# A change to a kernel

A Trainium2 kernel in Tile. Each change is traced through the code before it is run; then its result is given, and at the end why.

## The inputs

From the reference program:

~~~python
D_MODEL = 1024
BATCH = 1
SEQ = 512
DEPTH = 2
GRID_W = 64
CTX_LEN = 256
HEAD_DIM = 64
ROPE_BASE = 10000.0
EPS = 1e-6
NEG_INF = -1e30
Q_BLOCK = 128
MLA_HEADS = 8
MLA_NOPE = 64
MLA_ROPE = 32
MLA_V = 64
MLA_Q_RANK = 256
MLA_KV_RANK = 128
MLA_IN = MLA_Q_RANK + MLA_KV_RANK + MLA_ROPE
NA_HEADS = 8
NA_KR_MAX = 8
NA_KC = 16
NA_CB = 16
NA_KB = 2 * NA_KC
SWA_HEADS = 16
SWA_KV_HEADS = 2
SWA_WINDOW = 128
SWA_BLOCK = 128
D_FF = (-(-8 * D_MODEL // 3) + 255) // 256 * 256
EVEN_IN = MLA_IN + 3 * NA_HEADS * HEAD_DIM
EVEN_OUT = MLA_HEADS * MLA_V + NA_HEADS * HEAD_DIM
ODD_IN = (SWA_HEADS + 2 * SWA_KV_HEADS) * HEAD_DIM
ODD_OUT = SWA_HEADS * HEAD_DIM
N_EVEN = (DEPTH + 1) // 2
N_ODD = DEPTH // 2
kernel_name = 'hybrid_mla_natten_swa_dit'
_drawn_inputs = setup_inputs
def setup_inputs(seed: int = 0) -> dict:
    key = jax.random.key(seed)
    ks = jax.random.split(key, 20)
    nrm = jax.random.normal
    f32 = jnp.float32
    return {
        'x': nrm(ks[0], (BATCH, SEQ, D_MODEL), f32),
        'c': nrm(ks[1], (BATCH, D_MODEL), f32),
        'ctx': nrm(ks[2], (BATCH, CTX_LEN, D_MODEL), f32),
        'c_ctx': nrm(ks[3], (D_MODEL,), f32),
        'mod_w': nrm(ks[4], (DEPTH, D_MODEL, 6 * D_MODEL), f32) * (0.5 * D_MODEL ** -0.5),
        'mod_b': nrm(ks[5], (DEPTH, 6 * D_MODEL), f32) * 0.02,
        'even_w_in': nrm(ks[6], (N_EVEN, D_MODEL, EVEN_IN), f32) * D_MODEL ** -0.5,
        'mla_q_norm': 1.0 + 0.02 * nrm(ks[7], (N_EVEN, MLA_Q_RANK), f32),
        'mla_kv_norm': 1.0 + 0.02 * nrm(ks[8], (N_EVEN, MLA_KV_RANK), f32),
        'mla_w_q_up': nrm(ks[9], (N_EVEN, MLA_Q_RANK, MLA_HEADS * (MLA_NOPE + MLA_ROPE)), f32) * MLA_Q_RANK ** -0.5,
        'mla_w_uk': nrm(ks[10], (N_EVEN, MLA_HEADS, MLA_KV_RANK, MLA_NOPE), f32) * MLA_NOPE ** -0.5,
        'mla_w_uv': nrm(ks[11], (N_EVEN, MLA_HEADS, MLA_KV_RANK, MLA_V), f32) * MLA_KV_RANK ** -0.5,
        'na_rel_bias': 0.2 * nrm(ks[12], (N_EVEN, NA_HEADS, 2 * NA_KR_MAX - 1, 2 * NA_KC - 1), f32),
        'even_w_out': nrm(ks[13], (N_EVEN, EVEN_OUT, D_MODEL), f32) * EVEN_OUT ** -0.5,
        'odd_w_in': nrm(ks[14], (N_ODD, D_MODEL, ODD_IN), f32) * D_MODEL ** -0.5,
        'swa_sinks': nrm(ks[15], (N_ODD, SWA_HEADS), f32),
        'odd_w_out': nrm(ks[16], (N_ODD, ODD_OUT, D_MODEL), f32) * ODD_OUT ** -0.5,
        'ffn_w_gate_up': nrm(ks[17], (DEPTH, D_MODEL, 2 * D_FF), f32) * D_MODEL ** -0.5,
        'ffn_w_down': nrm(ks[18], (DEPTH, D_FF, D_MODEL), f32) * D_FF ** -0.5,
        'final_norm': 1.0 + 0.02 * nrm(ks[19], (D_MODEL,), f32),
    }
def setup_inputs(seed=0):
    import zlib
    import numpy as np
    out = dict(_drawn_inputs(seed))
    spreads = {}
    factors = {'mla_q_norm': 8.0,
     'mla_kv_norm': 8.0,
     'na_rel_bias': 8.0,
     'swa_sinks': 28.791,
     'final_norm': 8.108}
    for name, (base, spread) in spreads.items():
        noise = np.random.default_rng([zlib.crc32(name.encode()), seed]).standard_normal(out[name].shape)
        drawn = base * np.exp(spread * noise) if base else spread * noise
        out[name] = jnp.asarray(drawn.astype(out[name].dtype))
    for name, factor in factors.items():
        out[name] = (out[name] * factor).astype(out[name].dtype)
    return out
~~~

## The kernel

This version passes the check below.

~~~python
from collections import deque
from contextlib import ExitStack
import numpy as np
import concourse.bass as bass
from concourse import mybir
from concourse._compat import with_exitstack
F32 = mybir.dt.float32
F32R = mybir.dt.float32r
AF = mybir.ActivationFunctionType
ALU = mybir.AluOpType
AX = mybir.AxisListType
P = 128
D = 1024
KT = D // P
NL = 512
NX = 256
NT = NL + NX
GW = 64
CB = 16
NBLK = 4
EPS = 1e-6
BIG = -1e30
NFF = 22
CHUNKS = ((0, 6), (6, 6), (12, 5), (17, 5))
MLA_SCALE = 96.0 ** -0.5
LOWEST = -3.0e38
LATS = slice(0, NL)
CTXS = slice(NL, NT)
BUFS = dict(b=27, raw=4, st=12, wr=3, wh=3, wl=3, p=5, ph=4, pl=4, sm=12, nb=3)
PBUFS = dict(s=3, t=2, o=1, d=2)
LAG = 1
BG = ((0, 0.5, 1, 2, 0), 4, 2)
STEPS = ((3, 5, 4, 5), 2, 2)
HALVES = (slice(0, 256), slice(256, 512))
SWAP8 = [(i // 16) * 16 + (i % 16 + 8) % 16 for i in range(32)]
SWAP16 = [(i + 16) % 32 for i in range(32)]
def span(n):
    return max(0, n - 1), min(NBLK, n + 2)
@with_exitstack
def hybrid_kernel(ctx: ExitStack, tc, I, out):
    nc = tc.nc
    sb = ctx.enter_context(tc.tile_pool(name="sb", bufs=1))
    ps = ctx.enter_context(tc.tile_pool(name="ps", bufs=1, space=bass.MemoryType.PSUM))
    dr = ctx.enter_context(tc.tile_pool(name="dr", bufs=1, space=bass.MemoryType.DRAM))
    count = [0]
    def T(tag, shape, dt=F32):
        count[0] += 1
        return sb.tile(shape, dt, tag=tag, name=f"{tag}_{count[0]}", bufs=BUFS.get(tag, 1))
    def B(dt=F32, tag="b"):
        return T(tag, [P, NT], dt)
    def PS(tag):
        count[0] += 1
        return ps.tile([P, 512], F32, tag=tag, name=f"ps{tag}_{count[0]}", bufs=PBUFS[tag])
    ring = [0]
    def PG():
        ring[0] += 1
        return PS("stsdtsd"[ring[0] % 7])
    def dma(o, i):
        return nc.sync.dma_start(f(o), f(i))
    V, S, G, PE = nc.vector, nc.scalar, nc.gpsimd, nc.tensor
    def f(ap):
        return ap.bitcast(F32) if ap.dtype == F32R else ap
    def const(name, shape, dt=F32):
        t = T(name if dt is F32 else "nb", shape, F32)
        dma(t, I[name])
        if dt is F32:
            return t
        r = T(name + "_r", shape, dt)
        S.copy(r, t)
        return r
    cond = T("cond", [P, 2, D])
    for v in range(2):
        G.dma_start(cond[:, v, :], I["cond"][v].partition_broadcast(P))
    X = [B() for _ in range(KT)]
    for k in range(KT):
        dma(X[k][:, LATS], I["xc"][k, :, LATS])
    modb = const("modb", [P, 96])
    ident_r = const("ident", [P, P], F32R)
    ident = f(ident_r)
    eps = T("eps", [P, 1])
    V.memset(eps, EPS)
    ones = T("ones", [P, P])
    V.memset(ones, 1.0)
    zeros = T("zeros", [P, 1])
    G.memset(zeros, 0.0)
    for v in range(2):
        S.activation(cond[:, v, :], cond[:, v, :], AF.Silu)
    raw, MOD = {}, {}
    def mod_tile(l, comp, m, vecs):
        w = T("wr", [P, D])
        dma(w, I["mod_w"][l * 48 + comp * 8 + m])
        for v in vecs:
            if m == 0:
                raw[l, comp, v] = T("raw", [P, 8]), T(f"mod{l}{comp}{v}", [P, 8])
            r, t = (x[:, m : m + 1] for x in raw[l, comp, v])
            junk = T("pl", [P, D], mybir.dt.bfloat16)
            V.tensor_tensor_reduce(out=junk, in0=w, in1=cond[:, v, :], op0=ALU.mult, op1=ALU.add, scale=1.0, scalar=0.0,
                                   accum_out=r)
            at = l * 48 + comp * 8 + m
            V.scalar_tensor_tensor(t, r, 1.0 if comp in (1, 4) else 0.0, modb[:, at : at + 1],
                                   op0=ALU.add, op1=ALU.add)
            MOD[l, comp, v, m] = t
            yield
    def all_mods():
        for comp in (2, 4, 3, 5):
            for m in range(KT):
                yield from mod_tile(0, comp, m, (0, 1))
        for comp in (1, 0):
            for m in range(KT):
                yield from mod_tile(1, comp, m, (0, 1))
        for comp in (2, 4, 3, 5):
            for m in range(KT):
                yield from mod_tile(1, comp, m, (0,))
    mods = all_mods()
    def bg(n=1):
        for _ in range(n):
            next(mods, None)
    def need(l, comp):
        while (l, comp, 0 if l else 1, KT - 1) not in MOD:
            bg()
    def load_w(src, kt, m, eng=None):
        r = T("wr", [P, kt * m])
        dma(r, src)
        h = T("wh", [P, kt, m], F32R)
        hf = h.rearrange("p k m -> p (k m)")
        S.copy(hf, r)
        lo = T("wl", [P, kt, m], F32R)
        (eng or V).tensor_tensor(lo.rearrange("p k m -> p (k m)"), r, f(hf), op=ALU.subtract)
        return h, lo
    def mm3(outs, w, mov, first=True, last=True):
        wh, wl = w
        n = len(mov)
        for o, c in outs:
            for k, (mh, ml) in enumerate(mov):
                PE.matmul(o, wh[:, k], mh[:, c], start=first and k == 0, stop=False)
                PE.matmul(o, wh[:, k], ml[:, c], start=False, stop=False)
                PE.matmul(o, wl[:, k], mh[:, c], start=False, stop=last and k == n - 1)
    def banks(cols, get, rows=P):
        return [(get()[:rows, : c.stop - c.start], c) for c in cols]
    def PQ():
        return PS("d")
    outs = [0, None]
    def PO():
        outs[0] += 1
        return outs[1][:, HALVES[outs[0] % 2]]
    def split(src, eng=None, dst=None):
        p, n = src.shape
        h, lo = dst or (B(F32R), B(F32R))
        S.copy(h[:p, :n], src)
        (eng or V).tensor_tensor(lo[:p, :n], src, f(h[:p, :n]), op=ALU.subtract)
        return h, lo
    def rstd(srcs, nfeat, c, r, get=PQ, tag="p"):
        n = c.stop - c.start
        acc = B(tag=tag)
        S.activation(acc[:, :n], srcs[0][:, c], AF.Square)
        for s in srcs[1:]:
            t = B(tag=tag)
            S.activation(t[:, :n], s[:, c], AF.Square)
            V.tensor_tensor(acc[:, :n], acc[:, :n], t[:, :n], op=ALU.add)
        m, d = n // P, get()
        col, diag = T("sm", [P, 6, 2]), B(tag=tag)
        col = col.rearrange("p a b -> p (a b)")[:, :m]
        for i in range(m):
            PE.matmul(d[:, i : i + 1], acc[:, i * P : (i + 1) * P], ones[:, :1], start=True, stop=True)
        S.activation(col, d[:, :m], AF.Sqrt, bias=eps, scale=1.0 / nfeat)
        V.reciprocal(col, col)
        V.tensor_tensor(diag[:, :n].rearrange("p (a b) -> p a b", b=P), ident.unsqueeze(1).to_broadcast([P, m, P]),
                        col.unsqueeze(2).to_broadcast([P, m, P]), op=ALU.mult)
        for i in range(0, n, 512):
            w = min(512, n - i)
            d = get()
            PE.matmul(d[:, :w], ones, diag[:, i : i + w], start=True, stop=True)
            S.copy(r[:, c.start + i : c.start + i + w], d[:, :w])
    def modulate(dst, src, k, r, l, comp, v, c):
        t = B(tag="p")
        h, lo = dst
        sc, sh = MOD[l, comp + 1, v, k], MOD[l, comp, v, k]
        V.scalar_tensor_tensor(t[:, c], src[:, c], sc, r[:, c], op0=ALU.mult, op1=ALU.mult)
        S.activation(h[:, c], t[:, c], AF.Identity, bias=sh, scale=1.0)
        V.scalar_tensor_tensor(lo[:, c], t[:, c], sh, f(h[:, c]), op0=ALU.add, op1=ALU.subtract)
    def normed(src, l, comp, streams, get):
        r = B()
        res = [(B(F32R), B(F32R)) for _ in range(KT)]
        for c, v in streams:
            rstd(src, D, c, r, get)
            for k in range(KT):
                modulate(res[k], src[k], k, r, l, comp, v, c)
        return res
    def rope(dst, src, tabs, swap, scale=1.0, tag="b"):
        p = src.shape[0]
        x, y = B(tag=tag), B(tag=tag)
        S.activation(x[:p, LATS], src, AF.Copy, scale=scale)
        V.stream_shuffle(y[:p, LATS], x[:p, LATS], mask=swap)
        G.tensor_tensor(x[:p, LATS], x[:p, LATS], tabs[:p, 0, :], op=ALU.mult)
        G.tensor_tensor(y[:p, LATS], y[:p, LATS], tabs[:p, 1, :], op=ALU.mult)
        G.tensor_tensor(dst, x[:p, LATS], y[:p, LATS], op=ALU.add)
    def put_v(v, kt, src):
        n = src.shape[1]
        d = v[:, kt * P : (kt + n) * P].rearrange("p (t x) -> p t x", x=P)
        S.copy(d[:, :, :64], src)
        V.tensor_tensor(d[:, :, 64:], src, f(d[:, :, :64]), op=ALU.subtract)
    def finish_pair(po, dn, nq):
        rc, hl = T("sm", [P, 6, 2]), T("sm", [P, 6, 4], F32R)
        h, lo = (hl.rearrange("p q (s x) -> p q s x", x=2)[:, :nq, :, x] for x in range(2))
        V.reciprocal(rc[:, :nq], dn[:, :nq])
        V.tensor_copy(h, rc[:, :nq])
        V.tensor_tensor(lo, rc[:, :nq], f(h), op=ALU.subtract)
        rows = B(F32R, "p")
        for q0, n in ((0, 4), (4, 2))[: 1 if nq == 4 else 2]:
            c = slice(q0 * P, (q0 + n) * P)
            d = PS("t")
            for i in range(n):
                PE.matmul(d[:4, i * P : (i + 1) * P], hl[:, q0 + i, :], ident_r, start=True, stop=True)
            S.copy(rows[:4, c], d[:4, : n * P])
            d = PS("t")
            PE.matmul(d[:, : n * P], sel, rows[:4, c], start=True, stop=True)
            V.tensor_tensor(po[:, c], po[:, c], d[:, : n * P], op=ALU.mult)
    def turned(blocks):
        n = len(blocks) * P
        o = PS("t")
        for i, b in enumerate(blocks):
            PE.transpose(o[:, i * P : (i + 1) * P], b, ident)
        h, lo = T("ph", [P, 512], F32R), T("pl", [P, 512], F32R)
        S.copy(h[:, :n], o[:, :n])
        V.tensor_tensor(lo[:, :n], o[:, :n], f(h[:, :n]), op=ALU.subtract)
        return h, lo
    def weighted(o, v, ps_qk, qtiles):
        kts = sorted({kt for _, kt in ps_qk}, key=lambda kt: (kt < 4, kt))
        qtiles = list(qtiles)
        units, cur = [], []
        for kt in kts:
            qs = [q for q in qtiles if (q, kt) in ps_qk]
            if len(cur) + len(qs) > 4:
                units.append(cur)
                cur = []
            cur += [(kt, q) for q in qs]
        units.append(cur)
        for u in units:
            h, lo = turned([ps_qk[q, kt] for kt, q in u])
            i = 0
            while i < len(u):
                kt = u[i][0]
                n = sum(1 for x in u if x[0] == kt)
                c = slice((u[i][1] - qtiles[0]) * P, (u[i][1] - qtiles[0] + n) * P)
                w = v[:, kt * P : (kt + 1) * P]
                PE.matmul(o[:, c], w, h[:, i * P : (i + n) * P], start=kt == kts[0], stop=False)
                PE.matmul(o[:, c], w, lo[:, i * P : (i + n) * P], start=False, stop=kt == kts[-1])
                i += n
    def gather_out(side, o, dst):
        n = dst.shape[1]
        t = T("pl", [P, 512])
        a, b = 64 * side, 64 - 64 * side
        S.copy(t[a : a + 64, :n], o[b : b + 64, :n])
        V.tensor_tensor(dst[a : a + 64], o[a : a + 64, :n], t[a : a + 64, :n], op=ALU.add)
    def exps(p, c, nm, dn):
        S.activation(p[:, c], p[:, c], AF.Exp, bias=nm, scale=-1.0, accum_out=dn)
    def take(p, c, s, bias, start, nm):
        V.tensor_tensor_reduce(out=p[:, c], in0=s, in1=bias, op0=ALU.add, op1=ALU.min, scale=-1.0, scalar=start,
                               accum_out=nm)
    def latent_job(qs, side, scores, v, reach, bias, start, dn, mx, dst):
        sc = PS("s")
        for i, n in enumerate(qs):
            scores(sc[:, i * NX : (i + 1) * NX], n, CTXS)
        blocks = {}
        for i, n in enumerate(qs):
            a, z = reach(n)
            w = (z - a) * P
            s = PS("s")[:, :w]
            scores(s, n, slice(a * P, z * P))
            p = B(tag="p")
            take(p, slice(w, w + NX), sc[:, i * NX : (i + 1) * NX], zeros.to_broadcast([P, NX]), start, mx(n))
            take(p, slice(0, w), s, bias(n), mx(n), mx(n))
            exps(p, slice(0, w + NX), mx(n), dn(n))
            for j, kt in enumerate([*range(a, z), 4, 5]):
                blocks[n, kt] = p[:, j * P : (j + 1) * P]
        yield
        o = PO()
        weighted(o, v, blocks, qs)
        gather_out(side, o, dst)
    def context_job(side, scores, v, dn, mx, dst):
        sc = PS("s")
        p = B(tag="p")
        blocks = {}
        for i in range(2):
            c = slice(i * NX, (i + 1) * NX)
            scores(sc[:, c], 4 + i, CTXS)
            take(p, c, sc[:, c], zeros.to_broadcast([P, NX]), -LOWEST, mx(4 + i))
            exps(p, c, mx(4 + i), dn(4 + i))
            for j in range(2):
                blocks[i, 4 + j] = p[:, i * NX + j * P : i * NX + (j + 1) * P]
        yield
        o = PO()
        weighted(o, v, blocks, [0, 1])
        gather_out(side, o, dst)
    def head(side, scores, v, reach, bias, start, sums, mins, po, ctx_q, then=None):
        def dn(q):
            return sums[:, q, side : side + 1]
        def mx(q):
            return mins[:, q, side : side + 1]
        def last(job):
            yield from job
            if then:
                beside(then)
        if ctx_q:
            yield context_job(side, scores, v, dn, mx, po[:, CTXS])
        for half in range(2):
            qs = (2 * half, 2 * half + 1)
            job = latent_job(qs, side, scores, v, reach, bias, start, dn, mx, po[:, HALVES[half]])
            yield last(job) if half else job
    side_work = deque()
    def step(n=1):
        for _ in range(n):
            while side_work:
                try:
                    next(side_work[0])
                    break
                except StopIteration:
                    side_work.popleft()
    def drain(gen=None):
        while side_work and (gen is None or gen in side_work):
            step()
    rate, len_jobs = [(0, 0)], [1]
    def attend(jobs, lag=LAG):
        todo_j = deque()
        outs[1] = PS("o")
        for j in jobs:
            next(j)
            todo_j.append(j)
            n, units = rate[0]
            bg(int(len_jobs[0] * units) - int((len_jobs[0] - 1) * units))
            len_jobs[0] += 1
            step(n - n // 2)
            if len(todo_j) > lag:
                next(todo_j.popleft(), None)
            step(n // 2)
        for j in todo_j:
            next(j, None)
    def new_q():
        return [T("st", [P, NT], F32R) for _ in range(2)]
    def new_k():
        return [(T("st", [P, NT], F32R), T("st", [P, NT], F32R)) for _ in range(2)]
    def put_q(ts, scale):
        def use(src, c):
            for side, t in enumerate(ts):
                r, x = slice(64 * side, 64 * side + 64), slice(64 - 64 * side, 128 - 64 * side)
                if scale is None:
                    S.copy(t[r, c], src[r])
                    G.tensor_tensor(t[x, c], src[r], f(t[r, c]), op=ALU.subtract)
                    continue
                S.activation(t[r, c], src[r], AF.Copy, scale=scale)
                V.scalar_tensor_tensor(t[x, c], src[r], scale, f(t[r, c]), op0=ALU.mult, op1=ALU.subtract)
        return use
    def put_k(ks):
        def use(src, c):
            for side, (k1, k2) in enumerate(ks):
                r, x = slice(64 * side, 64 * side + 64), slice(64 - 64 * side, 128 - 64 * side)
                S.copy(k1[r, c], src[r])
                S.copy(k1[x, c], src[r])
                V.tensor_tensor(k2[r, c], src[r], f(k1[r, c]), op=ALU.subtract)
                V.tensor_tensor(k2[x, c], src[r], f(k1[r, c]), op=ALU.subtract)
        return use
    def put(t, rows=P, scale=1.0):
        def use(src, c):
            S.activation(t[:rows, c], src, AF.Copy, scale=scale)
        return use
    def stacked_scores(t1, ks):
        def scores(o, q, keys):
            x = t1[:, q * P : (q + 1) * P]
            PE.matmul(o, x, ks[0][:, keys], start=True, stop=False)
            PE.matmul(o, x, ks[1][:, keys], start=False, stop=True)
        return scores
    r = B()
    rstd(X, D, LATS, r, lambda: PS("t"))
    A = [(B(F32R), B(F32R)) for _ in range(KT)]
    def load_start(k):
        w = T("wr", [P, 768])
        dma(w, I["w_start"][k])
        return split(w, dst=(T("wh", [P, 768], F32R), T("wl", [P, 768], F32R)))
    def three(o, a, b, first, last):
        PE.matmul(o, a[0], b[0], start=first, stop=False)
        PE.matmul(o, a[0], b[1], start=False, stop=False)
        PE.matmul(o, a[1], b[0], start=False, stop=last)
    def start_products(k, c, ov, oqk):
        w = load_start(k)
        wv = [x[:, :512] for x in w]
        for i, o in enumerate(ov):
            tok = slice(c.start + i * P, c.start + (i + 1) * P)
            three(o, [x[:, tok] for x in A[k]], wv, k == 0, k == KT - 1)
        for i, o in enumerate(oqk):
            three(o, [x[:, 512 + i * P : 640 + i * P] for x in w], [x[:, c] for x in A[k]], k == 0, k == KT - 1)
    ov = [PS("s"), PS("s"), PS("s"), PS("t")]
    oqk = [PS("d"), PS("d")]
    for k in range(KT):
        for comp in (1, 0):
            for _ in mod_tile(0, comp, k, (0, 1)):
                pass
        dma(X[k][:, CTXS], I["xc"][k, :, CTXS])
        modulate(A[k], X[k], k, r, 0, 0, 0, LATS)
        start_products(k, LATS, ov, oqk)
    sel = const("sel", [4, P], F32R)
    rstd(X, D, CTXS, r, lambda: PS("t"))
    for k in range(KT):
        modulate(A[k], X[k], k, r, 0, 0, 1, CTXS)
    VN = [[B(F32R) for _ in range(2)] for _ in range(4)]
    def put_vs(vs, kt, o):
        for h in range(8):
            put_v(vs[h // 2][h % 2], kt, o[:, 64 * h : 64 * h + 64].unsqueeze(1))
    t1, ks = new_q(), new_k()
    put_q(t1, 0.125)(oqk[0], LATS)
    put_k(ks)(oqk[1], LATS)
    for t in range(4):
        put_vs(VN, t, ov[t])
    ov = [PS("s"), PS("s")]
    oqk = [PS("d")[:, :NX], PS("t")[:, :NX]]
    for k in range(KT):
        start_products(k, CTXS, ov, oqk)
    put_q(t1, 0.125)(oqk[0], CTXS)
    put_k(ks)(oqk[1], CTXS)
    for t in range(2):
        put_vs(VN, 4 + t, ov[t])
    def project(src, use, cols=(LATS, CTXS), m=P, every=2):
        w = load_w(src, KT, m)
        for c in cols:
            o, _ = banks([c], PQ, m)[0]
            for k in range(KT):
                mm3([(o, c)], (w[0][:, k : k + 1], w[1][:, k : k + 1]), A[k : k + 1], k == 0, k == KT - 1)
                if k % every == every - 1:
                    yield
            use(o, c)
    def beside(gen):
        side_work.append(gen)
        return gen
    def nb_tiles(h):
        ts = [T("nb", [P, 640]) for _ in range(2)]
        for i in range(2):
            dma(ts[i], I["nb"][h, i])
        cut = (slice(0, 256), slice(256, 640), slice(0, 384), slice(384, 640))
        return lambda n: ts[n // 2][:, cut[n]]
    def put_rope(t, tabs, swap, rows=P, scale=1.0, tag="b"):
        def use(src, c):
            if c is LATS:
                rope(t[:rows, c], src, tabs, swap, scale, tag)
            else:
                S.activation(t[:rows, c], src, AF.Copy, scale=scale)
        return use
    def gained(tiles, g0):
        r = B()
        rstd(tiles, P * len(tiles), slice(0, NT), r, tag="b")
        res = []
        for i, t in enumerate(tiles):
            V.scalar_tensor_tensor(t, t, gains[:, g0 + i : g0 + i + 1], r, op0=ALU.mult, op1=ALU.mult)
            res.append(split(t, G))
        return res
    rope0 = const("rope0", [P, 2, NL])
    gains = const("mla_gain", [P, 3])
    ON, lat_raw, kr = [], [], []
    sets = [(t1, ks)]
    def na_operands(p):
        sets.append((new_q(), new_k()))
        yield from project(I["w_in0"][p], put_q(sets[p][0], 0.125))
        yield from project(I["w_in0"][p + 4], put_k(sets[p][1]))
    def latent_raw(i):
        lat_raw.append(B())
        yield from project(I["w_in0"][8 + i], put(lat_raw[i]))
    def finish(po, sums, nq):
        finish_pair(po, sums, nq)
        yield
    def cut(w, a, m):
        return w[0][:, :, a : a + m], w[1][:, :, a : a + m]
    def up(w, mov, use):
        for c in (LATS, CTXS):
            o = banks([c], PQ)
            mm3(o, w, mov)
            use(*o[0])
            yield
    VM, KR, QR, KA, QA = [], [], [], [], []
    kn, qn, wu = [], [], {}
    ROPE, NOPE, USED = (slice(64, 96), slice(32, 64)), (slice(0, 64), slice(64, 128)), (slice(0, 96), slice(0, 128))
    def latent_key():
        kr.append(B())
        yield from project(I["w_kr"], put_rope(kr[0], rope0, SWAP8, 32, tag="p"), m=32)
    def latent_norms():
        wu["ckv"] = gained(lat_raw[2:], 2)
        yield
        wu["cq"] = gained(lat_raw[:2], 0)
        yield
    def mla_prepare():
        wu["kv"] = load_w(I["w_ukv"], 2, 512, G)
        w = load_w(I["w_qr"], 2, 256, G)
        wu["qn"] = load_w(I["w_qn"], 2, 512, G)
        KR.extend(split(kr[0][:32, :NT], G))
        VM.extend([B(F32R) for _ in range(2)] for _ in range(4))
        yield
        yield from pair_ups(0)
        for i in range(2):
            t = B()
            yield from up(cut(w, i * P, P), wu["cq"], put_rope(t, rope0, SWAP8, scale=MLA_SCALE))
            QR.append(split(t, G))
    def pair_ups(p):
        kn.append(B())
        qn.append(B())
        wk = wu["kv"]
        yield from up(cut((wk[0][:, 0:1], wk[1][:, 0:1]), p * P, P), wu["ckv"], put(kn[p]))
        yield from up(cut(wu["qn"], p * P, P), wu["cq"], put(qn[p], scale=MLA_SCALE))
        for t0, n in ((0, 4), (4, 2)):
            o = PQ()
            for i in range(n):
                tok = slice((t0 + i) * P, (t0 + i + 1) * P)
                three(o[:, i * P : (i + 1) * P], [x[:, tok] for x in wu["ckv"][0]],
                      [x[:, 1, p * P : (p + 1) * P] for x in wk], True, True)
            for s in range(2):
                put_v(VM[p][s], t0, o[:, : n * P].rearrange("p (t x) -> p t x", x=P)[:, :, 64 * s : 64 * s + 64])
            yield
    def na_jobs():
        for p in range(4):
            gs = [beside(na_operands(p + 1))] if p < 3 else []
            gs += [beside(latent_raw(i)) for i in ((), (0, 1), (2,), ())[p]]
            if p == 2:
                gs += [beside(latent_key())]
            if p == 3:
                beside(latent_norms())
                beside(mla_prepare())
            rate[0] = STEPS[0][p], BG[0][p]
            po = B()
            sums, mins = T("sm", [P, 6, 2]), T("sm", [P, 6, 2])
            for s in range(2):
                t1, ks = sets[p]
                yield from head(s, stacked_scores(t1[s], ks[s]), VN[p][s], span, nb_tiles(2 * p + s), -LOWEST, sums, mins,
                                po, True, finish(po, sums, 6) if s else None)
            for g in gs:
                drain(g)
            ON.append(po)
    attend(na_jobs())
    drain()
    KA += [[T("st", [P, NT], F32R) for _ in range(2)] for _ in range(2)]
    QA += [[[T("st", [P, NT], F32R) for _ in range(2)] for _ in range(2)] for _ in range(2)]
    for t in [*KA[1], *QA[1][0], *QA[1][1]]:
        S.copy(t[:32], zeros[:32].to_broadcast([32, NT]))
    for s in range(2):
        for i in range(2):
            S.copy(KA[s][i][ROPE[s]], f(KR[i][:32]))
    def latent_operands(h):
        p, s = divmod(h, 2)
        r, u = NOPE[s], USED[s]
        rr = slice(32 * (h % 4), 32 * (h % 4) + 32)
        (ka, kc), (qa, qb) = KA[s], QA[s][p % 2]
        for x, (hi, lo) in ((kn[p], (ka, kc)), (qn[p], (qa, qb))):
            S.copy(hi[r], x[r])
            G.tensor_tensor(lo[r], x[r], f(hi[r]), op=ALU.subtract)
        G.dma_start(qa[ROPE[s]], QR[h // 4][0][rr])
        G.dma_start(qb[ROPE[s]], QR[h // 4][1][rr])
        def scores(o, q, keys):
            q = slice(q * P, (q + 1) * P)
            PE.matmul(o, qa[u, q], ka[u, keys], start=True, stop=False)
            PE.matmul(o, qb[u, q], ka[u, keys], start=False, stop=False)
            PE.matmul(o, qa[u, q], kc[u, keys], start=False, stop=True)
        return scores
    OM, O = [], []
    def mla_jobs():
        rate[0] = STEPS[1], BG[0][4]
        ready = [latent_operands(0), latent_operands(1)]
        for h in range(8):
            p, s = divmod(h, 2)
            if s == 0:
                g = beside(pair_ups(p + 1)) if p < 3 else None
                po = B()
                sums, mins = T("sm", [P, 6, 2]), T("sm", [P, 6, 2])
            yield from head(s, ready[h], VM[p][s], lambda n: (0, 4), lambda n: zeros.to_broadcast([P, NL]), -LOWEST, sums,
                            mins, po, True, finish(po, sums, 6) if s else None)
            if s == 0 and g:
                drain(g)
            if h < 6:
                ready.append(latent_operands(h + 2))
            if h == 6:
                O.extend(split(o) for o in ON)
            if s == 1:
                OM.append(po)
    attend(mla_jobs())
    drain()
    need(0, 2)
    H = []
    for k in range(KT):
        t = B()
        dma(t, I["xc"][k])
        H.append(t)
    O += [split(o, dst=(B(F32R, "st"), B(F32R))) for o in OM]
    def add_residual(m, o, l, comp, v, c, dst=None):
        g = MOD[l, comp, v, m]
        if dst is None or v:
            V.scalar_tensor_tensor((dst or H[m])[:, c], o, g, H[m][:, c], op0=ALU.mult, op1=ALU.add)
            return
        d = dst[:, c].rearrange("p (r n c) -> p n r c", n=4, r=8)
        for n in range(NBLK):
            b = slice(n * P, (n + 1) * P)
            V.scalar_tensor_tensor(d[:, n], o[:, b].rearrange("p (r c) -> p r c", r=8), g,
                                   H[m][:, b].rearrange("p (r c) -> p r c", r=8), op0=ALU.mult, op1=ALU.add)
    def output(src, mov, l, comp, streams, dst=None):
        for c, v in streams:
            for m in range(KT):
                w = load_w(src(m), len(mov), P)
                o = banks([c], PG)
                mm3(o, w, mov)
                add_residual(m, o[0][0], l, comp, v, c, dst and dst[m])
                bg(BG[2])
    STREAMS0 = ((LATS, 0), (CTXS, 1))
    STREAMS1 = ((HALVES[0], 0), (HALVES[1], 0))
    output(lambda m: I["w_out0"][m], O, 0, 2, STREAMS0)
    def ffn(l, streams):
        need(l, 3)
        need(l, 4)
        a = normed(H, l, 3, streams, PG)
        wide = [c for c, _ in streams] if l == 0 else [LATS]
        for ci, (k0, kc) in enumerate(CHUNKS):
            hs = []
            for j in range(k0, k0 + kc):
                cols = [c for c, _ in streams] if j < 2 else wide
                s = B(tag="p")
                dst = [B(F32R, "st") for i in range(2)]
                og = banks(cols, PG)
                mm3(og, load_w(I["w_gu"][l, j, 0], KT, P), a)
                for o, c in og:
                    S.activation(s[:, c], o, AF.Silu)
                ou = banks(cols, PG)
                mm3(ou, load_w(I["w_gu"][l, j, 1], KT, P), a)
                for o, c in ou:
                    V.tensor_tensor(s[:, c], s[:, c], o, op=ALU.mult)
                    S.copy(dst[0][:, c], s[:, c])
                    V.tensor_tensor(dst[1][:, c], s[:, c], f(dst[0][:, c]), op=ALU.subtract)
                hs.append(dst)
                bg(BG[1])
            need(l, 5)
            src = lambda m: I["w_dn"][l, m, :, k0 * P : (k0 + kc) * P]
            if ci < len(CHUNKS) - 1:
                for m in range(KT):
                    o = banks(wide, PG)
                    mm3(o, load_w(src(m), kc, P), hs)
                    for i, (x, c) in enumerate(o):
                        add_residual(m, x, l, 5, i, c)
            else:
                new = [B() for _ in range(KT)] if l == 0 else None
                output(src, hs, l, 5, streams, new)
        return new
    H = ffn(0, STREAMS0)
    need(1, 0)
    need(1, 1)
    A = normed(H, 1, 0, STREAMS0, PG)
    parked = []
    for k in range(KT):
        t = dr.tile([P, NL], F32, name=f"parked{k}")
        dma(t, H[k][:, LATS])
        parked.append(t)
    rope1 = T("rope0", [P, 2, NL])
    dma(rope1, I["rope1"])
    mask = T("nb", [P, 384])
    dma(mask, I["swa_mask"])
    sink_bc = const("sink_bc", [P, 16])
    sink_neg = T("sink_neg", [P, 16])
    V.tensor_scalar(sink_neg, sink_bc, -1.0, None, op0=ALU.mult)
    k32, v32, KS = B(), B(), new_k()
    beside(project(I["w_in1"][8], put_rope(k32, rope1, SWAP16)))
    drain()
    put_k(KS)(k32, slice(0, NT))
    beside(project(I["w_in1"][9], put(v32)))
    drain()
    VS = [B(F32R), B(F32R)]
    for t in range(6):
        o = PS("t")
        PE.transpose(o[:, :P], v32[:, t * P : (t + 1) * P], ident)
        for s in range(2):
            put_v(VS[s], t, o[:, :P].rearrange("p (t x) -> p t x", x=P)[:, :, 64 * s : 64 * s + 64])
    def swa_bias(n):
        a, z = span(n)
        return mask[:, (a - n + 1) * P : (z - n + 1) * P]
    sets = {}
    def swa_queries(p):
        q, sets[p] = B(), new_q()
        yield from project(I["w_in1"][p], put_rope(q, rope1, SWAP16, scale=0.125), (LATS,))
        put_q(sets[p], None)(q[:, LATS], LATS)
    OS, O = [], []
    def swa_finish(p, po, sums, mins):
        extra = T("sm", [P, 4, 2])
        for s in range(2):
            S.activation(extra[:, :, s], mins[:, :4, s], AF.Exp, bias=sink_bc[:, 2 * p + s : 2 * p + s + 1], scale=1.0)
        V.tensor_tensor(sums[:, :4], sums[:, :4], extra, op=ALU.add)
        finish_pair(po, sums, 4)
        yield
    def swa_jobs():
        for p in range(8):
            kv = p // 4
            g = beside(swa_queries(p + 2)) if p < 6 else None
            po = B()
            sums, mins = T("sm", [P, 6, 2]), T("sm", [P, 6, 2])
            for s in range(2):
                h = 2 * p + s
                yield from head(s, stacked_scores(sets[p][s], KS[kv]), VS[kv], span, swa_bias, sink_neg[:, h : h + 1], sums,
                                mins, po, False, swa_finish(p, po, sums, mins) if s else None)
            if g:
                drain(g)
            OS.append(po)
    beside(swa_queries(0))
    beside(swa_queries(1))
    drain()
    rate[0] = STEPS[2], 0
    attend(swa_jobs())
    drain()
    need(1, 2)
    H = []
    for k in range(KT):
        t = B()
        dma(t[:, LATS], parked[k])
        H.append(t)
    O = [split(o[:, LATS], dst=(B(F32R, "st"), B(F32R))) for o in OS]
    output(lambda m: I["w_out1"][m], O, 1, 2, STREAMS1)
    ffn(1, STREAMS1)
    fn = const("final_norm", [P, 8])
    r = B()
    for c in HALVES:
        rstd(H, D, c, r, PG)
        for m in range(KT):
            o = B(tag="p")
            V.scalar_tensor_tensor(o[:, c], H[m][:, c], fn[:, m : m + 1], r[:, c], op0=ALU.mult, op1=ALU.mult)
            dma(out[m, :, c], o[:, c])
def _panels(w, m=P):
    k, n = w.shape
    return np.ascontiguousarray(w.reshape(k // P, P, n // m, m).transpose(2, 1, 0, 3)).reshape(n // m, P, -1)
def _rope_table(pos, half, rep):
    inv = (np.float32(10000.0) ** (-np.arange(0, half, 2, dtype=np.float32) / np.float32(half))).astype(np.float32)
    rows = []
    for x in pos:
        ang = inv[:, None] * x.astype(np.float32)[None, :]
        c, s = np.cos(ang), np.sin(ang)
        rows.append(np.stack([np.concatenate([c, c]), np.concatenate([-s, s])], axis=1))
    return np.ascontiguousarray(np.tile(np.concatenate(rows), (rep, 1, 1)).astype(np.float32))
def _arrange(a):
    t = np.arange(NL)
    n, rr, cc = t // 128, (t // CB) % 8, t % CB
    perm = rr * GW + n * CB + cc
    r = {}
    xc = np.concatenate([a["x"][0][perm], a["ctx"][0]], axis=0)
    r["xc"] = xc.T.reshape(KT, P, NT)
    r["cond"] = np.concatenate([a["c"], a["c_ctx"][None]], axis=0)
    r["mod_w"] = a["mod_w"].transpose(0, 2, 1).reshape(96, P, D)
    r["modb"] = a["mod_b"].reshape(96, P).T
    w = a["even_w_in"][0]
    mla, na = w[:, :416], w[:, 416:]
    r["w_in0"] = _panels(np.concatenate([na[:, :1024], mla[:, :384]], axis=1))
    r["w_kr"] = _panels(mla[:, 384:], 32)[0]
    r["w_start"] = np.concatenate([na[:, 1024:], na[:, :128], na[:, 512:640]], axis=1).reshape(KT, P, 768)
    qu = a["mla_w_q_up"][0].reshape(256, 8, 96)
    r["w_qn"] = _panels(qu[:, :, :64].reshape(256, 512), 512)[0]
    r["w_qr"] = _panels(qu[:, :, 64:].reshape(256, 256), 256)[0]
    uk = a["mla_w_uk"][0].transpose(1, 0, 2).reshape(P, 512)
    uv = a["mla_w_uv"][0].transpose(1, 0, 2).reshape(P, 512)
    r["w_ukv"] = np.concatenate([uk, uv], axis=1)
    r["mla_gain"] = np.concatenate([a["mla_q_norm"][0].reshape(2, P), a["mla_kv_norm"]], axis=0).T
    r["rope0"] = _rope_table((perm // GW, perm % GW), 16, 4)
    r["rope1"] = _rope_table((t // GW, t % GW), 32, 2)
    bias = np.pad(a["na_rel_bias"][0], ((0, 0), (0, 0), (0, 1)), constant_values=BIG)
    u = np.arange(P)
    ur, uc = u // CB, u % CB
    tiles = []
    for qb in range(NBLK):
        for kb in range(*span(qb)):
            qc, kc = qb * CB + uc[:, None], kb * CB + uc[None, :]
            start = np.clip(qc - 8, 0, GW - 16)
            ok = (kc >= start) & (kc < start + 16)
            tiles.append(bias[:, ur[None, :] - ur[:, None] + 7, np.where(ok, kc - qc + 15, 31)])
    r["nb"] = np.concatenate(tiles, axis=2).reshape(8, P, 2, 640).transpose(0, 2, 1, 3)
    r["w_out0"] = _panels(np.concatenate([a["even_w_out"][0][512:], a["even_w_out"][0][:512]], axis=0))
    gu = a["ffn_w_gate_up"].reshape(2, KT, P, 2, NFF, P)
    r["w_gu"] = gu.transpose(0, 4, 3, 2, 1, 5).reshape(2, NFF, 2, P, 1024)
    dn = a["ffn_w_down"].reshape(2, NFF, P, KT, P)
    r["w_dn"] = dn.transpose(0, 3, 2, 1, 4).reshape(2, KT, P, NFF * P)
    r["w_in1"] = _panels(a["odd_w_in"][0])
    r["w_out1"] = _panels(a["odd_w_out"][0])
    s = a["swa_sinks"][0]
    r["sink_bc"] = np.tile(s[None], (P, 1))
    d = u[:, None] - u[None, :]
    prev, nxt = np.where(d <= 0, 0, BIG), np.where(d >= 0, 0, BIG)
    r["swa_mask"] = np.concatenate([prev, 0 * d, nxt], axis=1)
    r["final_norm"] = a["final_norm"].reshape(8, P).T
    r["ident"] = np.eye(P)
    r["sel"] = (np.arange(4)[:, None] // 2 == u[None, :] // 64).astype(np.float32)
    return {k: np.ascontiguousarray(x, dtype=np.float32) for k, x in r.items()}
_INS = ['x', 'c', 'ctx', 'c_ctx', 'mod_w', 'mod_b', 'even_w_in', 'mla_q_norm', 'mla_kv_norm', 'mla_w_q_up',
        'mla_w_uk', 'mla_w_uv', 'na_rel_bias', 'even_w_out', 'odd_w_in', 'swa_sinks', 'odd_w_out',
        'ffn_w_gate_up', 'ffn_w_down', 'final_norm']
_OUTS = [((1, 512, 1024), 'float32')]
def kernel(**inputs):
    import numpy as _np
    import concourse.bacc as _bacc
    import concourse.tile as _tile
    from concourse import mybir as _mybir
    from concourse.bass_utils import run_bass_kernel_spmd as _run
    nc = _bacc.Bacc("TRN2", target_bir_lowering=False, num_devices=1)
    arrays, args = {}, {}
    for name, a in _arrange({n: _np.asarray(inputs[n]) for n in _INS}).items():
        arrays[f"in_{name}_dram"] = a
        args[name] = nc.dram_tensor(f"in_{name}_dram", a.shape, _mybir.dt.from_np(a.dtype), kind="ExternalInput").ap()
    out = nc.dram_tensor("out_0_dram", (KT, P, NL), F32, kind="ExternalOutput").ap()
    with _tile.TileContext(nc) as tc:
        hybrid_kernel(tc, args, out)
    r = _run(nc, [arrays], core_ids=[0])
    got = r.results[0]["out_0_dram"].reshape(D, NL)
    return _np.ascontiguousarray(got.T)[None]
~~~

## The check

Each version is built for the chip and then run in the instruction-level simulator with its race detector on. The run must end, and the outputs must be finite and agree with the reference within bounds. A version can fail by a data race, a semaphore race, a deadlock, NaN or inf, wrong values, a read of memory that it has not written, or a refusal by the build. The simulator fills memory that was never written with NaN and refuses most reads of bytes that still belong to an earlier tile. Tile gives a tile its slot at its first write; tiles of one tag take their slots in the order in which the code first writes them, while other ready work may be reordered; a deadlock over slots is found when the kernel is built.

## Change 1, to the kernel above

~~~diff
--- before.py
+++ after.py
@@ -29,7 +29,7 @@
 BUFS = dict(b=27, raw=4, st=12, wr=3, wh=3, wl=3, p=5, ph=4, pl=4, sm=12, nb=3)
 PBUFS = dict(s=3, t=2, o=1, d=2)
 LAG = 1
-BG = ((0, 0.5, 1, 2, 0), 4, 2)
+BG = ((0.5, 0.5, 1, 1, 0), 4, (2, 0), (0, 0))
 STEPS = ((3, 5, 4, 5), 2, 2)
 HALVES = (slice(0, 256), slice(256, 512))
 SWAP8 = [(i // 16) * 16 + (i % 16 + 8) % 16 for i in range(32)]
@@ -115,9 +115,10 @@
     def bg(n=1):
         for _ in range(n):
             next(mods, None)
-    def need(l, comp):
-        while (l, comp, 0 if l else 1, KT - 1) not in MOD:
+    def mod(*which):
+        while which not in MOD:
             bg()
+        return MOD[which]
     def load_w(src, kt, m, eng=None):
         r = T("wr", [P, kt * m])
         dma(r, src)
@@ -149,14 +150,16 @@
         S.copy(h[:p, :n], src)
         (eng or V).tensor_tensor(lo[:p, :n], src, f(h[:p, :n]), op=ALU.subtract)
         return h, lo
-    def rstd(srcs, nfeat, c, r, get=PQ, tag="p"):
+    def square_sum(acc, src, c, tag="p"):
         n = c.stop - c.start
-        acc = B(tag=tag)
-        S.activation(acc[:, :n], srcs[0][:, c], AF.Square)
-        for s in srcs[1:]:
-            t = B(tag=tag)
-            S.activation(t[:, :n], s[:, c], AF.Square)
-            V.tensor_tensor(acc[:, :n], acc[:, :n], t[:, :n], op=ALU.add)
+        t = B(tag=tag)
+        S.activation(t[:, :n], src[:, c], AF.Square)
+        if acc is None:
+            return t
+        V.tensor_tensor(acc[:, :n], acc[:, :n], t[:, :n], op=ALU.add)
+        return acc
+    def rstd(acc, nfeat, c, r, get=PQ, tag="p"):
+        n = c.stop - c.start
         m, d = n // P, get()
         col, diag = T("sm", [P, 6, 2]), B(tag=tag)
         col = col.rearrange("p a b -> p (a b)")[:, :m]
@@ -171,21 +174,37 @@
             d = get()
             PE.matmul(d[:, :w], ones, diag[:, i : i + w], start=True, stop=True)
             S.copy(r[:, c.start + i : c.start + i + w], d[:, :w])
+    def rms(srcs, c, r, get=PQ, tag="p"):
+        acc = None
+        for s in srcs:
+            acc = square_sum(acc, s, c, tag)
+        rstd(acc, P * len(srcs), c, r, get, tag)
     def modulate(dst, src, k, r, l, comp, v, c):
         t = B(tag="p")
         h, lo = dst
-        sc, sh = MOD[l, comp + 1, v, k], MOD[l, comp, v, k]
+        sc, sh = mod(l, comp + 1, v, k), mod(l, comp, v, k)
         V.scalar_tensor_tensor(t[:, c], src[:, c], sc, r[:, c], op0=ALU.mult, op1=ALU.mult)
         S.activation(h[:, c], t[:, c], AF.Identity, bias=sh, scale=1.0)
         V.scalar_tensor_tensor(lo[:, c], t[:, c], sh, f(h[:, c]), op0=ALU.add, op1=ALU.subtract)
-    def normed(src, l, comp, streams, get):
-        r = B()
-        res = [(B(F32R), B(F32R)) for _ in range(KT)]
-        for c, v in streams:
-            rstd(src, D, c, r, get)
+    class Norm:
+        def __init__(self, src, use):
+            self.src, self.use, self.acc, self.r = src, use, None, None
+        def add(self, k, c):
+            self.acc = square_sum(self.acc if k else None, self.src[k], c)
+        def rest(self, acc, c, v):
+            self.r = self.r or B()
+            rstd(acc, D, c, self.r, PG)
+            yield
             for k in range(KT):
-                modulate(res[k], src[k], k, r, l, comp, v, c)
-        return res
+                self.use(k, self.r, c, v)
+                yield
+    def modulated(src, l, comp):
+        res = []
+        def use(k, r, c, v):
+            if k == len(res):
+                res.append((B(F32R), B(F32R)))
+            modulate(res[k], src[k], k, r, l, comp, v, c)
+        return Norm(src, use), res
     def rope(dst, src, tabs, swap, scale=1.0, tag="b"):
         p = src.shape[0]
         x, y = B(tag=tag), B(tag=tag)
@@ -370,7 +389,7 @@
             PE.matmul(o, x, ks[1][:, keys], start=False, stop=True)
         return scores
     r = B()
-    rstd(X, D, LATS, r, lambda: PS("t"))
+    rms(X, LATS, r, lambda: PS("t"))
     A = [(B(F32R), B(F32R)) for _ in range(KT)]
     def load_start(k):
         w = T("wr", [P, 768])
@@ -398,7 +417,7 @@
         modulate(A[k], X[k], k, r, 0, 0, 0, LATS)
         start_products(k, LATS, ov, oqk)
     sel = const("sel", [4, P], F32R)
-    rstd(X, D, CTXS, r, lambda: PS("t"))
+    rms(X, CTXS, r, lambda: PS("t"))
     for k in range(KT):
         modulate(A[k], X[k], k, r, 0, 0, 1, CTXS)
     VN = [[B(F32R) for _ in range(2)] for _ in range(4)]
@@ -445,7 +464,7 @@
         return use
     def gained(tiles, g0):
         r = B()
-        rstd(tiles, P * len(tiles), slice(0, NT), r, tag="b")
+        rms(tiles, slice(0, NT), r, tag="b")
         res = []
         for i, t in enumerate(tiles):
             V.scalar_tensor_tensor(t, t, gains[:, g0 + i : g0 + i + 1], r, op0=ALU.mult, op1=ALU.mult)
@@ -577,7 +596,6 @@
                 OM.append(po)
     attend(mla_jobs())
     drain()
-    need(0, 2)
     H = []
     for k in range(KT):
         t = B()
@@ -585,7 +603,7 @@
         H.append(t)
     O += [split(o, dst=(B(F32R, "st"), B(F32R))) for o in OM]
     def add_residual(m, o, l, comp, v, c, dst=None):
-        g = MOD[l, comp, v, m]
+        g = mod(l, comp, v, m)
         if dst is None or v:
             V.scalar_tensor_tensor((dst or H[m])[:, c], o, g, H[m][:, c], op0=ALU.mult, op1=ALU.add)
             return
@@ -594,21 +612,27 @@
             b = slice(n * P, (n + 1) * P)
             V.scalar_tensor_tensor(d[:, n], o[:, b].rearrange("p (r c) -> p r c", r=8), g,
                                    H[m][:, b].rearrange("p (r c) -> p r c", r=8), op0=ALU.mult, op1=ALU.add)
-    def output(src, mov, l, comp, streams, dst=None):
-        for c, v in streams:
+    def output(src, mov, l, comp, streams, norm, units, dst=None):
+        rest = iter(())
+        for i, (c, v) in enumerate(streams):
             for m in range(KT):
                 w = load_w(src(m), len(mov), P)
                 o = banks([c], PG)
                 mm3(o, w, mov)
                 add_residual(m, o[0][0], l, comp, v, c, dst and dst[m])
-                bg(BG[2])
+                norm.add(m, c)
+                next(rest, None)
+                bg(units[i])
+            for _ in rest:
+                pass
+            rest = norm.rest(norm.acc, c, v)
+        for _ in rest:
+            pass
     STREAMS0 = ((LATS, 0), (CTXS, 1))
     STREAMS1 = ((HALVES[0], 0), (HALVES[1], 0))
-    output(lambda m: I["w_out0"][m], O, 0, 2, STREAMS0)
-    def ffn(l, streams):
-        need(l, 3)
-        need(l, 4)
-        a = normed(H, l, 3, streams, PG)
+    norm, a = modulated(H, 0, 3)
+    output(lambda m: I["w_out0"][m], O, 0, 2, STREAMS0, norm, BG[2])
+    def ffn(l, a, streams, new, norm):
         wide = [c for c, _ in streams] if l == 0 else [LATS]
         for ci, (k0, kc) in enumerate(CHUNKS):
             hs = []
@@ -628,7 +652,6 @@
                     V.tensor_tensor(dst[1][:, c], s[:, c], f(dst[0][:, c]), op=ALU.subtract)
                 hs.append(dst)
                 bg(BG[1])
-            need(l, 5)
             src = lambda m: I["w_dn"][l, m, :, k0 * P : (k0 + kc) * P]
             if ci < len(CHUNKS) - 1:
                 for m in range(KT):
@@ -637,13 +660,13 @@
                     for i, (x, c) in enumerate(o):
                         add_residual(m, x, l, 5, i, c)
             else:
-                new = [B() for _ in range(KT)] if l == 0 else None
-                output(src, hs, l, 5, streams, new)
-        return new
-    H = ffn(0, STREAMS0)
-    need(1, 0)
-    need(1, 1)
-    A = normed(H, 1, 0, STREAMS0, PG)
+                while new is not None and len(new) < KT:
+                    new.append(B())
+                output(src, hs, l, 5, streams, norm, BG[3], new)
+    new = []
+    norm, A = modulated(new, 1, 0)
+    ffn(0, a, STREAMS0, new, norm)
+    H = new
     parked = []
     for k in range(KT):
         t = dr.tile([P, NL], F32, name=f"parked{k}")
@@ -703,23 +726,20 @@
     rate[0] = STEPS[2], 0
     attend(swa_jobs())
     drain()
-    need(1, 2)
     H = []
     for k in range(KT):
         t = B()
         dma(t[:, LATS], parked[k])
         H.append(t)
     O = [split(o[:, LATS], dst=(B(F32R, "st"), B(F32R))) for o in OS]
-    output(lambda m: I["w_out1"][m], O, 1, 2, STREAMS1)
-    ffn(1, STREAMS1)
+    norm, a = modulated(H, 1, 3)
+    output(lambda m: I["w_out1"][m], O, 1, 2, STREAMS1, norm, (0, 0))
+    def finished(m, r, c, v):
+        o = B(tag="p")
+        V.scalar_tensor_tensor(o[:, c], H[m][:, c], fn[:, m : m + 1], r[:, c], op0=ALU.mult, op1=ALU.mult)
+        dma(out[m, :, c], o[:, c])
     fn = const("final_norm", [P, 8])
-    r = B()
-    for c in HALVES:
-        rstd(H, D, c, r, PG)
-        for m in range(KT):
-            o = B(tag="p")
-            V.scalar_tensor_tensor(o[:, c], H[m][:, c], fn[:, m : m + 1], r[:, c], op0=ALU.mult, op1=ALU.mult)
-            dma(out[m, :, c], o[:, c])
+    ffn(1, a, STREAMS1, None, Norm(H, finished))
 def _panels(w, m=P):
     k, n = w.shape
     return np.ascontiguousarray(w.reshape(k // P, P, n // m, m).transpose(2, 1, 0, 3)).reshape(n // m, P, -1)
~~~

### Trace

1. Hunks in order.
- `BG` gets new background rates, and entries 2 and 3 become pairs.
- `need` becomes `mod(*which)`, which pulls `mods` until one key exists.
- `rstd` is cut into `square_sum`, `rstd(acc, ...)` and `rms` (tags "p" or "b", "sm", PSUM through `get`).
- `modulate` fetches through `mod`.
- `normed` becomes class `Norm` plus `modulated`, which allocates "b" tiles lazily.
- The start, `gained` and CTXS calls go through `rms`.
- `need(0, 2)` is removed.
- `add_residual` uses `mod`.
- `output` gains `norm` and `units`, and interleaves the first stream's norm with the second stream's products.
- `ffn` takes `a`, `new` and `norm`; the top-level calls are rewired.
- The final norm becomes `finished`.

2. Names. Every `need` call is gone from the diffed code: (0,2), (l,3), (l,4), (l,5), (1,0), (1,1), (1,2). All `rstd` callers are converted: start LATS, start CTXS, `gained`, and the norm/final sites. `rms` passes `P * len(srcs)`, which is 1024 for X and 128 times the tile count in `gained`, as before. `units[i]` indexes pairs `(2, 0)`, `(0, 0)` and `(0, 0)` over two streams. `BG[0]` still has five entries. `self.r or B()` tests a tile for truth; `(dst or H[m])` already does so with a tile in the layer-0 CTXS path.

3. Can `mod` spin for ever on a key that never appears? Layer 0 comps 1 and 0 are filled directly in the start loop. `all_mods` gives (0; 2,4,3,5) for v 0 and 1, (1; 1,0) for v 0 and 1, and (1; 2,4,3,5) for v 0 only. `STREAMS1` has v = 0 in both halves, and in layer 1 `wide = [LATS]` makes the inner index 0. Every requested key is generated.

4. Progress of `mods`. Each p of `na_jobs` has 6 jobs (context plus two halves, two sides), so rates 0.5, 0.5, 1, 1 give 3+3+6+6 = 18 yields: comp 2 (16) and m = 0 of comp 4. The LATS pass of `w_out0` adds 16, giving 34: comp 4 is done, plus 2 of comp 3. The norm pulls the remaining comp 3 tiles on demand, to 48. The first FFN's 22 calls of `bg(4)` exceed the 80 left. Each `MOD[...] = t` is assigned after the instruction writing `t`, so each reader follows its writer in code.

5. Does a half-finished `mod_tile` clog "wr"? After v = 0 the generator pauses with `w` held, one slot of 3. `load_w` releases its `r` after the copy and the subtraction, so two slots still circulate. "raw" has 4 slots; comps run one after another at two tiles each at most, and the start's interleaved comps 1 and 0 use exactly 4.

6. "b" during `output` for `w_out0`. Live at entry: H 8, the split of ON 8, the low halves of OM's split 4, together 20 of 27. The LATS `rest` begins inside the CTXS loop while O is still needed. Trip m=0: `norm.add(0, CTXS)`, then `rstd` writes r: 21. Trips m=1,2,3 run `use(0..2)`: 23, 25, 27. Trip m=4 runs `use(3)`, and `res[3]` finds no slot. Total demand is 8+12+1+16 = 37. Is this a slot cycle?

7. What frees slots is the last CTXS matmul on O at m=7. It needs "wr", "wh", "wl" and a PSUM bank, all turned over by copies, subtractions and `add_residual`, which write H tiles that already exist. None of them first-writes a "b" tile, so "b" order does not bind them, and other ready work may pass the waiting activation.

8. Tag "p" in that wait, 5 slots: the CTXS `acc` holds one. The blocked `t` of `use(3)`, `use(4)`, `use(5)` hold three by m=6. The `square_sum` temporary at m=7 takes the fifth and is freed by its add; then `use(6)` takes it. That is exactly full, yet no matmul depends on "p". After m=7's matmuls the 12 O slots return, `res[3]` onward get theirs, each `t` is freed, and the trailing `for _ in rest` runs `use(7)`. Final "b": 8+1+16 = 25. Then the CTXS `rstd` reuses `self.r` and needs one "p" slot for `diag`. The suspected cycle is opened by PE work that waits on nothing blocked.

9. Which `acc` does the delayed generator use? `norm.rest(norm.acc, c, v)` binds the tile at the call, before `add(0, c)` replaces `self.acc`. `self.acc if k else None` starts a fresh tile per stream. Each fills `[:, :n]`, the same n `rstd` reads: 512 for LATS, 256 for CTXS or halves. No unwritten byte enters the sum.

10. Layer-0 FFN, last chunk. `new` is filled by `while ... len(new) < KT` before `output`; `Norm.src` is that same list object. LATS writes `new[m]` before `norm.add` reads it. "b": old H 8 plus new 8 plus r = 17, leaving 10, five pairs; CTXS trip m also retires `H[m]`. `use(5)` at m=6 has ample slots. `a`'s 16 were last read by the gate/up products, which precede `output`; if `new` waits for them, nothing earlier waits for `new`. End: 8+1+16 = 25.

11. Closures. `add_residual` reads H; `H = new` is executed only after `ffn` returns, so the old H is used inside, as intended. `A` is rebound to `res`, empty then but complete (8 pairs, both streams) before `project` uses it. `use` appends when `k == len(res)`, which happens only in the first stream.

12. Layer 1 output. H 8 and O's low halves 8 (O's high halves are in "st") make 16, r 17, five pairs reach 27; `use(5)` and `use(6)` may wait for the m=7 matmuls as in step 8, holding only two "p" slots beside `acc`. H carries only LATS columns, and the halves stay inside them.

13. Final norm. `fn` is loaded before `ffn(1, ...)`. `finished` reads `H[m][:, first half]` while the second stream writes the second half of `H[m]`: disjoint columns, and Tile tracks dependencies. Could it read H before its last addition? `rest` for a half is built after that half's eight `add_residual` calls. Every `out[m, :, c]` is stored once.

14. PSUM. `rest` takes two more tiles through `PG` between products: a column-sum bank and a broadcast bank. Each is evacuated by ScalarE with no open accumulation left in it; `output`'s own group is closed and drained by `add_residual` before `next(rest)` in code. The Trainium skill warns that a new group's first matmul clears flags over its whole 2 KiB bank; each `PS` tile is a bank of its own (128×512 fp32), so an open group elsewhere keeps its flags.

15. Space and legality. `BUFS` and tile shapes are unchanged, and no new tag appears. The moved instructions keep their engines and operand kinds; GpSimd is given no PSUM operand.

16. Weighing. The arithmetic is unchanged apart from issue order. The riskiest new access is the first write of `res[3]` during the `w_out0` CTXS loop, over-subscribed at 37 of 27; it is closed by `mm3(o, w, mov)` at m=7, which frees O without needing "b" or "p". A slot deadlock is the residual risk should the scheduler not pass the waiting write. The forecast is that the version passes.

Verdict before the run: it passes the check (chance of passing: 82 in 100).

### Result

The version passed the check.

## Why change 1 passed

A near version read memory that it had not written, or went out of bounds:

~~~text
RuntimeError: Attempt to read data for sbuf tensor p_1185_5102 (id: 855) accessed memory that's potentially conflicting with
  - p_1143_4910 (line 48, id: 817)
~~~

From that version to this one:

~~~diff
--- before.py
+++ after.py
@@ -30,5 +30,5 @@
 PBUFS = dict(s=3, t=2, o=1, d=2)
 LAG = 1
-BG = ((0.5, 0.5, 0.5, 0.5, 0), 5, (3, 0), (0, 0))
+BG = ((0.5, 0.5, 1, 1, 0), 4, (2, 0), (0, 0))
 STEPS = ((3, 5, 4, 5), 2, 2)
 HALVES = (slice(0, 256), slice(256, 512))
@@ -192,7 +192,7 @@
         def add(self, k, c):
             self.acc = square_sum(self.acc if k else None, self.src[k], c)
-        def rest(self, c, v):
+        def rest(self, acc, c, v):
             self.r = self.r or B()
-            rstd(self.acc, D, c, self.r, PG)
+            rstd(acc, D, c, self.r, PG)
             yield
             for k in range(KT):
@@ -626,5 +626,5 @@
             for _ in rest:
                 pass
-            rest = norm.rest(c, v)
+            rest = norm.rest(norm.acc, c, v)
         for _ in rest:
             pass
~~~

`rest` is a generator, so nothing in its body runs when `output` builds it. Its first `next(rest, None)` comes in the next stream's trip m = 0, after `norm.add(m, c)` has already put a fresh tile in `self.acc`, because `self.acc if k else None` starts over at k = 0. The passing code is safe because `rest = norm.rest(norm.acc, c, v)` evaluates the finished sum at the call, and `rstd(acc, D, c, self.r, PG)` uses that tile.

The near version has `rest = norm.rest(c, v)` and reads `self.acc` inside the body. In the first such `output`, the LATS `rstd` would then take the CTXS tile, of which `square_sum` has written only `[:, :n]` with n = 256. Its matmuls read `acc[:, i * P : (i + 1) * P]` for i = 0 to 3, so columns 256 to 511 still hold an earlier "p" tile. That fits the message: a read of `p_1185_5102` conflicting with `p_1143_4910`. The message does not name the statement, but the other differing line, `BG`, changes only how many modulation tiles are pulled and when, and writes no part of `acc`.

The deciding rule is in the code: a generator argument is fixed at the call, an attribute read before the first `yield` at the first `next`. The refusal of stale bytes is the simulator's. With `STREAMS1` both widths are 256, so the same slip would give finite wrong norms there (not run).

On a chip. No chip run of this version is shown, and a pass in the simulator leaves that open.

The trace in hindsight. The forecast was right. Step 9 decided it: the argument is bound "at the call, before `add(0, c)` replaces `self.acc`", which is exactly what the near version lacks. Recounted: 18 and 34 yields, 48 after the norm, 80 left against 88; "b" at 20, then 37 wanted of 27, and 25 at the end; "p" full at five. One slip is in step 1: `BG` had three entries, so only its entry 2 becomes a pair and entry 3 is new. 

The pass settles step 16's residual doubt about a slot deadlock in the build, and with it steps 6 to 8 and 12, where allocations wait for the m = 7 matmuls. Step 7 rested on Tile letting ready work pass a waiting write. Step 16 ranked the slot pressure as riskiest, while the near run shows the accumulator binding was the place that broke.

To carry over. When work is moved into a Python generator that is advanced later, check for each attribute it reads whether the code reassigns that attribute between building the generator and the `next` that reads it; pass such a tile as an argument and compare the width written with the width read.
